# A change to a kernel

A Trainium2 kernel in raw Bass for eight cores. Each change is traced through the code before it is run; then its result is given, and at the end why.

## The inputs

From the reference program:

~~~python
D_MODEL = 1024
BATCH = 1
SEQ = 512
DEPTH = 1
CHUNK = 64
Q_BLOCK = 128
DSA_WIDTH = D_MODEL // 2
DSA_HEAD_DIM = 64
DSA_HEADS = DSA_WIDTH // DSA_HEAD_DIM
IDX_HEADS = 8
IDX_DIM = 64
TOPK_MAX = 256
HG_WIDTH = D_MODEL - DSA_WIDTH
HG_DK = 128
HG_HEADS = HG_WIDTH // HG_DK
HG_DV = HG_WIDTH // HG_HEADS
D_FF = ((8 * D_MODEL // 3 + 255) // 256) * 256
ALPHA = (2.0 * DEPTH) ** 0.25
BETA = (8.0 * DEPTH) ** -0.25
LN_EPS = 1e-5
RMS_EPS = 1e-6
SPLIT_SIZES = (DSA_WIDTH, DSA_WIDTH, DSA_WIDTH, IDX_HEADS * IDX_DIM, IDX_DIM, IDX_HEADS,
               HG_HEADS * HG_DK, HG_HEADS * HG_DK, HG_WIDTH, HG_WIDTH)
D_PROJ = sum(SPLIT_SIZES)
kernel_name = "hybrid_dsa_hgrn2_deepnorm_block"
_drawn_inputs = setup_inputs
def setup_inputs(seed: int = 0) -> dict:
    key = jax.random.key(seed)
    keys = jax.random.split(key, 16)
    f32 = jnp.float32
    x = jax.random.normal(keys[0], (BATCH, SEQ, D_MODEL), f32)
    col_scale = []
    for j, s in enumerate(SPLIT_SIZES):
        col_scale.append(jnp.full((s,), BETA if j in (2, 8) else 1.0, f32))
    col_scale = jnp.concatenate(col_scale)
    w_in = jax.random.normal(keys[1], (DEPTH, D_MODEL, D_PROJ), f32) * (D_MODEL ** -0.5) * col_scale
    w_out = jax.random.normal(keys[2], (DEPTH, D_MODEL, D_MODEL), f32) * (D_MODEL ** -0.5) * BETA
    hg_lb_logits = 0.1 * jax.random.normal(keys[3], (DEPTH + 1, HG_HEADS * HG_DK), f32)
    hg_norm_g = 1.0 + 0.02 * jax.random.normal(keys[4], (DEPTH, HG_WIDTH), f32)
    ln1_g = 1.0 + 0.02 * jax.random.normal(keys[5], (DEPTH, D_MODEL), f32)
    ln1_b = 0.02 * jax.random.normal(keys[6], (DEPTH, D_MODEL), f32)
    w_gate = jax.random.normal(keys[7], (DEPTH, D_MODEL, D_FF), f32) * (D_MODEL ** -0.5) * BETA
    w_up = jax.random.normal(keys[8], (DEPTH, D_MODEL, D_FF), f32) * (D_MODEL ** -0.5) * BETA
    w_down = jax.random.normal(keys[9], (DEPTH, D_FF, D_MODEL), f32) * (D_FF ** -0.5) * BETA
    ln2_g = 1.0 + 0.02 * jax.random.normal(keys[10], (DEPTH, D_MODEL), f32)
    ln2_b = 0.02 * jax.random.normal(keys[11], (DEPTH, D_MODEL), f32)
    return {"x": x, "w_in": w_in, "w_out": w_out, "hg_lb_logits": hg_lb_logits,
            "hg_norm_g": hg_norm_g, "ln1_g": ln1_g, "ln1_b": ln1_b, "w_gate": w_gate,
            "w_up": w_up, "w_down": w_down, "ln2_g": ln2_g, "ln2_b": ln2_b}
def setup_inputs(seed=0):
    import zlib
    import numpy as np
    out = dict(_drawn_inputs(seed))
    spreads = {}
    factors = {'hg_lb_logits': 3.249,
     'hg_norm_g': 8.0,
     'ln1_g': 2.694,
     'ln1_b': 2.732,
     'ln2_g': 2.921,
     'ln2_b': 2.83}
    for name, (base, spread) in spreads.items():
        noise = np.random.default_rng([zlib.crc32(name.encode()), seed]).standard_normal(out[name].shape)
        drawn = base * np.exp(spread * noise) if base else spread * noise
        out[name] = __import__('jax').numpy.asarray(drawn.astype(out[name].dtype))
    for name, factor in factors.items():
        out[name] = (out[name] * factor).astype(out[name].dtype)
    return out
~~~

## The kernel

This version passes the check below. Parts that the changes do not touch are left out, as marked.

~~~python
from contextlib import ExitStack
import concourse.bass as bass
from concourse import mybir
F32 = mybir.dt.float32
F32R = mybir.dt.float32r
I32 = mybir.dt.int32
ALU = mybir.AluOpType
ACT = mybir.ActivationFunctionType
CORES = 8
P = 128
SEQ, D = 512, 1024
OWN = SEQ // CORES
PRIOR = SEQ - OWN
TILES = SEQ // P
KT = D // P
HEADS, DH = 8, 64
PAIRS = HEADS // 2
TOPK = 128
HG = 4
CH = 64
PRIOR_CHUNKS = PRIOR // CH
# ... lines 22 to 25 left out
IDX_SCALE = (64 ** -0.5) * (8 ** -0.5)
# ... lines 27 to 29 left out
LEVELS = [32, 16, 8, 4, 2, 1]
NL = len(LEVELS)
# ... lines 32 to 34 left out
OWN_COLUMNS = ((1536, 2120), (0, 3656))
OUT_TILES = [4, 5, 6, 7, 0, 1, 2, 3]
# ... lines 37 to 44 stand in the diff
         + [("value", 3144, 0), ("value", 3144, 1)]
         + [("in", "dv", 1280, 256)]
         + [("out", i) for i in range(KT // 2)]
         + [("ffn", c, i) for c in range(len(CHUNKS)) for i in range(KT // ffn_tiles(c))]
# ... lines 49 to 54 stand in the diff
OUT0 = SLABS.index(("out", 0))
DOWN0 = SLABS.index(("down", 0))
# ... lines 57 to 63 stand in the diff
    if SLABS[m][:3] == ("in", "dk", 768):
        FREED.append((RING, DECAYED))
    if SLABS[m][:3] == ("in", "dv", 1024):
# ... lines 67 to 69 left out
    if SLABS[m][:3] == ("in", "dv", 1280):
        FREED += [(RING + 4 + i, m) for i in range(4)]
PLACES = RING + 8
def slot_of(n):
    return FREED[n][0]
def loaded(n):
    return 16 * sum(1 for m in range(1, n + 1) if slot_of(m) == slot_of(n))
# ... lines 77 to 82 stand in the diff
X1T_BANK = (7, 4, 2, 3)
AT_BANK = [2 * (h // 4) + h % 2 for h in range(HEADS)]
# ... lines 85 to 113 left out
def array_of(n):
    def name(m):
        kind = SLABS[m][0]
        return "ik" if SLABS[m][1] == "ik" else "in" if kind in ("own", "value") else kind
    return name(n), sum(1 for m in range(n) if name(m) == name(n))
def build(nc, xT, x_own, absent, columns, ln1_g, ln1_b, ln2_g, ln2_b, slabs, out):
    with ExitStack() as ctx:
        def sem(name):
            return ctx.enter_context(nc.semaphore(name))
        top = [16512]
        def at(name, shape, dt, offset):
            return nc.alloc_sbuf_tensor_at(name, shape, dt, offset=offset)
# ... lines 126 to 134 left out
        ident = keep("ident", [P, P])
        level_mask = keep("level_mask", [P, NL, CH // 2], I32)
        dist = keep("dist", [P, SEQ])
        gone = keep("gone", [P, SEQ])
# ... lines 139 to 146 left out
        iw2 = keep("iw2", [P, PAIRS])
# ... lines 148 to 151 left out
        chunk_sum = keep("chunk_sum", [P, HG, PRIOR_CHUNKS])
# ... lines 153 to 159 left out
        xT_hi = keep("xT_hi", [P, KT, SEQ], F32R)
        xT_lo = keep("xT_lo", [P, KT, SEQ], F32R)
        raw_at = top[0]
        ring = keep("ring", [P, RING, 2048])
# ... lines 164 to 169 stand in the diff
        kkT = keep("kkT", [P, HG, SEQ])
        G_at = top[0]
        GT = keep("GT", [P, HG, SEQ])
        yT_at = top[0]
# ... lines 174 to 181 left out
        ik2_at = top[0]
        ik2 = keep("ik2", [P, SEQ])
        score_at = top[0]
        score = keep("score", [P, SEQ])
        hq_at = top[0]
        hqT = keep("hqT", [P, HG, OWN])
        kk_own = keep("kk_own", [P, HG, OWN])
        G_own = keep("G_own", [P, HG, OWN])
        qgT = keep("qgT", [P, HG, OWN])
        AT_at = top[0]
        AT = keep("AT", [P, TILES, HG, OWN])
        AT_lo = at("AT_lo", [P, TILES, HG * OWN], F32R, AT_at)
        AT_hi = at("AT_hi", [P, TILES, HG * OWN], F32R, ik2_at)
        o_rms = keep("o_rms", [P, 2])
        hgT = keep("hgT", [P, HG, OWN])
        aT = keep("aT", [P, PAIRS, OWN])
        x_raw = at("x_raw", [P, KT, SEQ], F32, kk_at)
        keep_state = at("keep_state", [P, SEQ], F32, bm_at)
# ... lines 200 to 205 stand in the diff
        ik_hi = at("ik_hi", [P, SEQ], F32R, bm_at + 4096)
        iq_parts = at("iq_parts", [P, PAIRS, 2, OWN], F32R, bm_at + 6144)
        iq_hi = at("iq_hi", [P, PAIRS, OWN], F32R, score_at)
        own_n = at("own_n", [P, 512], F32, bm_at + 2048)
        x1 = at("x1", [P, 512], F32, hq_at + 2048)
# ... lines 211 to 220 left out
        ps = ctx.enter_context(nc.psum_tensor("ps", [P, 8, 512], F32))
        x_loaded = [sem(f"x_loaded{i}") for i in range(len(FIRST))]
        slab_loaded = [sem(f"slab_loaded{s}") for s in range(PLACES)]
        first_loaded = [sem(f"first_loaded{i}") for i in range(len(FIRST))]
# ... lines 225 to 230 stand in the diff
        unit_done, unit_out = sem("unit_done"), sem("unit_out")
        own_copied, own_ps, own_out = sem("own_copied"), sem("own_ps"), sem("own_out")
        iw_ready, ik_ready = sem("iw_ready"), sem("ik_ready")
        ik_hi_done, ik_lo_done, iq_step = sem("ik_hi_done"), sem("ik_lo_done"), sem("iq_step")
        idx_done, rel_done, acc_done, acc_shifted = (sem(s) for s in ("idx_done", "rel_done", "acc_done", "acc_shifted"))
        topk_step, mask_ready, mask_spread, bias_ready = (
            sem(s) for s in ("topk_step", "mask_ready", "mask_spread", "bias_ready"))
        lb_step, lb_exp = sem("lb_step"), sem("lb_exp")
        f_done, kk_done, ln_done, G_done = sem("f_done"), sem("kk_done"), sem("ln_done"), sem("G_done")
        suffix, own_kept, R_done, R_exp, kd_mul = (sem(s) for s in ("suffix", "own_kept", "R_done", "R_exp", "kd_mul"))
        prior_ps, prior_out = sem("prior_ps"), sem("prior_out")
        lev_sub, lev_exp, lev_mul, lev_ps, A_step = (
            sem(s) for s in ("lev_sub", "lev_exp", "lev_mul", "lev_ps", "A_step"))
        qg_exp, qg_mul = sem("qg_exp"), sem("qg_mul")
        A_hi_done, A_lo_done = sem("A_hi_done"), sem("A_lo_done")
# ... lines 246 to 253 left out
        stats_done, stats_spread = sem("stats_done"), sem("stats_spread")
        x1T_ps, x1T_act, x1T_dve, x1_step = sem("x1T_ps"), sem("x1T_act"), sem("x1T_dve"), sem("x1_step")
        silu_done, h_done, h_ps, hT_out = (sem(s) for s in ("silu_done", "h_done", "h_ps", "hT_out"))
        last_step, stored = sem("last_step"), sem("stored")
        block = ctx.enter_context(nc.Block())
        def raw(n):
            s = slot_of(n)
            return ring[:, s, :] if s < RING else more[s - RING][:]
# ... lines 262 to 276 stand in the diff
        @block.sync
        def _(sp):
            def load(n):
                before = FREED[n][1]
                if before == DECAYED:
                    sp.wait_ge(kd_mul, 1)
                elif before == LOGITS:
                    sp.wait_ge(qk_done, 2)
                elif before == TURNED:
                    sp.wait_ge(pT_done, PAIRS)
                elif before is not None:
                    wait_used(sp, before)
# ... lines 289 to 300 stand in the diff
            sp.dma_start(gone[0:OWN, :], absent.partition_broadcast(OWN).rearrange("p a s -> p (a s)")
                         ).then_inc(gone_loaded, 16)
            for n in range(OWN_SLABS[KT // 2], own_rows[0]):
                load(n)
            sp.wait_ge(lev_ps, 1)
            sp.dma_start(x1[:], x_own).then_inc(res_loaded, 16)
            for n in range(own_rows[0], parameters[0]):
                load(n)
            sp.wait_ge(unit_done, OF_KIND["y"][3] + 1)
            for t, v in ((g1, ln1_g), (b1, ln1_b), (g2, ln2_g), (b2, ln2_b)):
                for half in range(2):
                    sp.dma_start(t[OWN * half:OWN * (half + 1), :],
                                 v[:, 512 * half:512 * (half + 1)].partition_broadcast(OWN).rearrange("p a d -> p (a d)")
                                 ).then_inc(par_loaded, 16)
            for n in range(parameters[0], NS):
                load(n)
            sp.wait_ge(last_step, 2)
            sp.dma_start(out[:, 0:256], x1[:, 0:256]).then_inc(stored, 16)
            sp.wait_ge(stored, 32)
        @block.tensor
        def _(pe):
            mm, turn = nc.tensor.matmul, nc.tensor.transpose
            def three(o, a_hi, a_lo, b_hi, b_lo, first, end):
                mm(o, a_hi, b_hi, start=first, stop=False)
                mm(o, a_hi, b_lo, start=False, stop=False)
                return mm(o, a_lo, b_hi, start=False, stop=end)
            def keep_warm(count):
                for _ in range(count):
# ... lines 329 to 343 stand in the diff
                if kind == "y":
                    pe.wait_ge(A_lo_done, 1)
                    for part in range(2):
                        for i in range(TILES):
                            c = slice(i * 512 + (2 * u + part) * P, i * 512 + (2 * u + part + 1) * P)
                            last = three(ps[:, j % 2, 256 * part:256 * part + 256], hi[:, c], lo[:, c],
# ... lines 350 to 358 stand in the diff
                        for kt in range(KT):
                            c = slice(kt * 256, kt * 256 + 256)
                            last = three(ps[:, j % 2, 256 * part:256 * part + 256], xT_hi[:, kt, i * P:(i + 1) * P],
                                         xT_lo[:, kt, i * P:(i + 1) * P], hi[:, c], lo[:, c], kt == 0, kt == KT - 1)
                else:
                    for kt in tiles:
                        c = slice((2 * kt + u) * P, (2 * kt + u + 1) * P)
                        last = three(ps[:, j % 2, :], hi[:, c], lo[:, c], xT_hi[:, kt, :], xT_lo[:, kt, :],
                                     kt == 0, kt == KT - 1)
                if KT - 1 in tiles:
# ... lines 369 to 389 stand in the diff
                    for half in range(2):
                        last = mm(ps[OWN * half:OWN * (half + 1), o_bank, 0:cols], stationary,
                                  raw(n)[:, (2 * kk + half) * cols:(2 * kk + half + 1) * cols],
                                  start=first and kk == 0, stop=end and kk == len(rows) - 1)
                last.then_inc(slab_used, 1)
            def own_products(p, parts=range(KT // 2)):
# ... lines 396 to 401 stand in the diff
            def own_turned(p):
                pe.wait_ge(own_copied, p + 1)
                if p:
                    pe.wait_ge(own_out, HQ + 1)
                for g in range(4):
                    last = turn(ps[:, 3, g * P:(g + 1) * P], own_n[:, g * P:(g + 1) * P], ident[:])
                last.then_inc(own_ps, 1)
            def four_heads(keys, h0, done):
                for h in range(h0, h0 + 4):
                    a, b = DH * (h % 2), OWN * AT_HALF[h]
                    last = mm(ps[b:b + OWN, 4 + AT_BANK[h], :], own_q[a:a + DH, h // 2, :], keys(a, h // 2),
# ... lines 413 to 433 left out
            def levels():
# ... lines 435 to 439 left out
                for l, m in enumerate(LEVELS):
                    bank, c = (6, 256 + 128 * l) if l < 2 else (7, 128 * (l - 2))
                    for h in range(HG):
                        X = E[:, l, h, :]
# ... lines 444 to 480 left out
            def weighted_values(g):
                pe.wait_ge(pT_out, 2 * (g // 2) + 2)
                bank = 4 if g < 2 else 7
                pe.wait_ge(masked, 1 if g < 2 else PAIRS)
                pe.wait_ge(unit_out, OF_KIND["dv"][1 if g < 2 else 3] + 1)
                for j in range(TILES):
                    for h in (2 * g, 2 * g + 1):
                        b, q = OWN * (h % 2), OWN * AT_HALF[h]
                        last = mm(ps[b:b + OWN, bank, (g % 2) * OWN:(g % 2 + 1) * OWN], vN[:, j, h * DH:(h + 1) * DH],
                                  pT[:, AT_BANK[h], j, q:q + OWN], start=(j == 0), stop=(j == TILES - 1))
                last.then_inc(pv_done, 1)
            def mix(i):
# ... lines 493 to 496 left out
                    pe.wait_ge(aT_out, i - 1)
                beside(MIX_BANK, OUT0 + i, 512, [(hgT if i < 2 else aT)[:, kt % 4, :] for kt in OUT_TILES[2 * i:2 * i + 2]],
# ... lines 499 to 516 stand in the diff
            unit(dk[3])
            unit(dv[0])
# ... lines 519 to 555 left out
            def turn_hidden(c):
# ... lines 557 to 559 left out
                for b in range(CHUNKS[c][1] // P):
                    last = turn(ps[:, 4 + c % 2, OWN * b:OWN * (b + 1)], h_n[OWN:P, c % 2, b * P:(b + 1) * P],
# ... lines 562 to 573 left out
        def _(act):
            def cp(o, i, scale=1.0):
                return nc.scalar.activation(o, i, ACT.Copy, scale=scale)
# ... lines 577 to 609 stand in the diff
                    c = 256 * (g // 2)
                    if g == 0:
                        act.wait_ge(mask_ready, 1)
                    cp(vN[:, 2 * u:2 * u + 2, c:c + 256], src.rearrange("p (i f) -> p i f", i=2)).then_inc(unit_out, 1)
                else:
                    cp(yT[:, 2 * g:2 * g + 2, :], src.rearrange("p (i f) -> p i f", i=2)).then_inc(unit_out, 1)
            def own_copy(p):
                wait_used(act, OWN_SLABS[(p + 1) * KT // 2 - 1])
# ... lines 618 to 622 left out
            def to_heads(p, scale):
# ... lines 624 to 626 left out
                cp(own_q[:], turned_of(p), scale).then_inc(own_out, 1)
            def exps(g):
                act.wait_ge(masked, g + 1)
                nc.scalar.activation(probs[:, g, :], probs[:, g, :], ACT.Exp, bias=nmax[:, g:g + 1], scale=-1.0,
                                     accum_out=rsum[:, g:g + 1]).then_inc(exp_done, 1)
# ... lines 632 to 653 stand in the diff
                    act.wait_ge(acc_done, g - 1)
# ... lines 655 to 667 stand in the diff
            nc.scalar.activation(qgT[:], G_own[:], ACT.Exp).then_inc(qg_exp, 1)
            own_copy(1)
            act.wait_ge(lev_sub, 2 * NL)
            nc.scalar.activation(E[:], E[:], ACT.Exp).then_inc(lev_exp, 1)
            out_of(dk[2])
# ... lines 673 to 682 stand in the diff
            cp(AT[0:OWN, 3, :, :].rearrange("p h t -> p (h t)"), ps[0:OWN, 5, 256:512]).then_inc(prior_out, 1)
            act.wait_ge(prior_out, 1)
# ... lines 685 to 698 stand in the diff
            turned_p(1)
            wait_used(act, VALUE0 + 1)
            for g in range(2):
                last = nc.scalar.activation(o_sq[:, g, :], ps[:, 6, g * P:(g + 1) * P], ACT.Square,
                                            accum_out=o_rms[:, g:g + 1])
            last.then_inc(sq_done, 1)
# ... lines 705 to 754 left out
            act.dma_start(out[:, 256:512], x1[:, 256:512]).then_inc(stored, 16)
        @block.vector
        def _(dve):
# ... lines 758 to 766 stand in the diff
                                ).then_inc(lo_done, 1)
            V.memset(eps_ln[:], LN_EPS)
            V.memset(eps_rms[:], RMS_EPS)
# ... lines 770 to 784 stand in the diff
            V.tensor_tensor(lb_e[:], lb_l, lb_m[:].unsqueeze(1).broadcast_to([P, 2, HG]), ALU.subtract).then_inc(lb_step, 1)
            dve.wait_ge(lb_exp, 1)
            V.tensor_tensor(lb_m[:], lb_e[:, 0, :], lb_e[:, 1, :], ALU.add).then_inc(lb_step, 1)
            dve.wait_ge(lb_step, 3)
            V.reciprocal(lb_m[:], lb_m[:]).then_inc(lb_step, 1)
            dve.wait_ge(lb_step, 4)
# ... lines 791 to 803 stand in the diff
            dve.wait_ge(iq_step, 1)
            for odd in range(2):
                rows = slice(OWN * odd, OWN * (odd + 1))
# ... lines 807 to 813 stand in the diff
                if g == 0:
                    ins = V.tensor_scalar(acc[:], rel[:, 0, :], iw2[:, 0:1], None, ALU.mult)
                else:
                    dve.wait_ge(acc_done, g)
                    ins = V.scalar_tensor_tensor(out=acc[:], in0=rel[:, g % 2, :], scalar=iw2[:, g:g + 1], in1=acc[:],
                                                 op0=ALU.mult, op1=ALU.add)
                ins.then_inc(acc_done, 1)
            dve.wait_ge(acc_shifted, 1)
            dve.wait_ge(consts_ready, 1)
            V.tensor_tensor(score[0:OWN, :], acc[0:OWN, :], half_sum[0:OWN, :], ALU.add).then_inc(topk_step, 1)
            dve.wait_ge(topk_step, 1)
            dve.wait_ge(gone_loaded, 16)
            V.scalar_tensor_tensor(out=score[0:OWN, :], in0=gone[0:OWN, :], scalar=NEG, in1=score[0:OWN, :],
# ... lines 827 to 832 stand in the diff
                    dve.wait_ge(topk_step, t + 2)
                    if t % 2 == 0:
                        V.max(out=top8[0:OWN, :], in_=score[0:OWN, :]).then_inc(topk_step, 1)
                    else:
# ... lines 837 to 889 stand in the diff
                V.tensor_tensor_reduce(out=probs[:, g, :], in0=ps[:, 4 + g, :], in1=probs[:, g, :], scale=-1.0,
                                       scalar=3.0e38, op0=ALU.add, op1=ALU.min, accum_out=nmax[:, g:g + 1]
                                       ).then_inc(masked, 1)
            for g in range(PAIRS):
                dve.wait_ge(exp_done, g + 1)
# ... lines 895 to 901 stand in the diff
                                ).then_inc(o_normed, 1)
            dve.wait_ge(o_turned, 1)
            dve.wait_ge(hg_scaled, HG)
            V.tensor_tensor(hgT[:].rearrange("p h t -> p (h t)"), ps[:, 6, 256:512],
                            hgT[:].rearrange("p h t -> p (h t)"), ALU.mult).then_inc(r_step, 1)
            def residual(s):
                wait_used(dve, (OUT0 + KT // 2, NS)[s] - 1)
# ... lines 909 to 953 left out
        def _(pool):
# ... lines 955 to 974 left out
            g.tensor_tensor(xo[:], xT_hi[:, :, PRIOR:SEQ].bitcast(F32), xT_lo[:, :, PRIOR:SEQ].bitcast(F32), ALU.add
                            ).then_inc(xo_ready, 1)
            then(g.iota(dist[:], pattern=[[-1, SEQ]], base=PRIOR, channel_multiplier=1,
                        allow_small_or_imprecise_dtypes=True))
            then(g.tensor_scalar(dist[OWN:P, :], dist[OWN:P, :], -float(OWN), None, ALU.add))
            then(g.tensor_scalar(score[:], dist[:], 0.0, None, ALU.max))
            then(g.tensor_scalar(dist[:], dist[:], -1.0, 0.0, ALU.mult, ALU.max))
# ... lines 982 to 988 stand in the diff
                g.tensor_scalar(kkT[:, h, :], GT[:, h, :], -1.0, 1.0, ALU.mult, ALU.add).then_inc(kk_done, 1)
            G4 = GT[:].rearrange("p h (c t) -> p h c t", t=CH)
            pool.wait_ge(suffix, PRIOR_CHUNKS)
            pool.wait_ge(own_kept, 2)
            for h in range(HG):
# ... lines 994 to 999 stand in the diff
                ref = G1[:, :, m - 1:m].broadcast_to([P, HG * CH // (2 * m), m])
                g.tensor_tensor(e1, ref, G1, ALU.subtract).then_inc(lev_sub, 1)
                g.tensor_tensor(e2, G2, ref, ALU.subtract).then_inc(lev_sub, 1)
            pool.wait_ge(R_exp, 1)
            g.tensor_tensor(kkT[:, :, 0:PRIOR], GT[:, :, 0:PRIOR], kkT[:, :, 0:PRIOR], ALU.mult).then_inc(kd_mul, 1)
# ... lines 1005 to 1031 left out
    shared.update((k, np.ascontiguousarray(v)) for k, v in rows.items())
# ... lines 1033 to 1039 left out
        own = tokens[OWN * c:OWN * (c + 1)]
# ... lines 1041 to 1051 left out
~~~

## The check

Each version is built for the chip and then run in the instruction-level simulator with its race detector on. The run must end, and the outputs must be finite and agree with the reference within bounds. A version can fail by a data race, a semaphore race, a deadlock, NaN or inf, wrong values, a read of memory that it has not written, or a refusal by the build. The simulator fills memory that was never written with NaN and refuses most reads of bytes that still belong to an earlier tile.

## Change 1, to the kernel above

~~~diff
--- before.py
+++ after.py
@@ -37,8 +37,8 @@
 FFN_TILES = [0, 1, 4, 5, 2, 3, 6, 7]
 def ffn_tiles(c):
     return 2 * 512 // CHUNKS[c][1]
-SLABS = ([("in", "hf", 2632, 256), ("in", "ik", 2048, 72)]
-         + [("own", 0, 0), ("own", 0, 1), ("in", "hf", 2888, 256), ("own", 0, 2), ("own", 0, 3)]
+SLABS = ([("value", 2632, 0), ("value", 2632, 1), ("in", "ik", 2048, 72)]
+         + [("own", 0, i) for i in range(KT // 2)]
          + [("in", "dk", 512, 256)]
          + [("own", 1, i) for i in range(KT // 2)]
          + [("in", "dk", 768, 256), ("in", "dv", 1024, 256), ("x", "y", 0, 256), ("x", "y", 1, 256)]
@@ -49,6 +49,7 @@
          + [("down", q) for q in range(FT // 2)])
 NS = len(SLABS)
 NDOWN = FT // 2
+HF_SLABS = [0, 1]
 SPLIT = [n for n, s in enumerate(SLABS) if s[0] in ("in", "x")]
 OWN_SLABS = [n for n, s in enumerate(SLABS) if s[0] == "own"]
 VALUE0 = SLABS.index(("value", 3144, 0))
@@ -57,7 +58,7 @@
 FFN_SLABS = [[n for n, s in enumerate(SLABS) if s[:2] == ("ffn", c)] for c in range(len(CHUNKS))]
 RING = 11
 DECAYED, LOGITS, TURNED = "decayed", "logits", "turned"
-USED = sorted(range(NS), key=lambda n: n + 2.5 * (n == SPLIT[2]))
+USED = list(range(NS))
 FREED = [(s, None) for s in range(RING)]
 for m in USED:
     FREED.append((FREED[m][0], m))
@@ -77,6 +78,7 @@
 UNITS = [(k, u, SLABS[n][1]) for k, n in enumerate(SPLIT) for u in range(2 if SLABS[n][3] == 256 else 1)]
 OF_KIND = {kind: [j for j, v in enumerate(UNITS) if v[2] == kind] for _, _, kind in UNITS}
 NU = len(UNITS)
+IK_BANK, IW_BANK = 4, 5
 MIX_BANK, DOWN_BANK = 5, 6
 FIRST = [(0, 1), (1, 2), (2, 4), (4, 6), (6, 8)]
 PIECE_OF = [i for i, (a, b) in enumerate(FIRST) for _ in range(a, b)]
@@ -164,6 +166,7 @@
         ring_lo = at("ring_lo", [P, RING, 2048], F32R, raw_at)
         w_hi_at = top[0]
         w_hi = keep("w_hi", [P, 2, 2048], F32R)
+        w_hi_flat = w_hi[:].rearrange("p k c -> p (k c)")
         xo_at = top[0]
         xo = keep("xo", [P, KT, OWN])
         kk_at = top[0]
@@ -200,6 +203,7 @@
         rel = at("rel", [P, 2, SEQ], F32, v_at)
         acc = at("acc", [P, SEQ], F32, v_at + 4096)
         half_sum = at("half_sum", [P, SEQ], F32, v_at + 6144)
+        ik_w = at("ik_w", [P, KT * P], F32R, yT_at)
         E = at("E", [P, NL, HG, OWN], F32, yT_at)
         pT = at("pT", [P, PAIRS, TILES, P], F32, kk_at)
         ik_lo = at("ik_lo", [P, SEQ], F32R, ik2_at)
@@ -225,6 +229,7 @@
         first_hi, first_lo = sem("first_hi"), sem("first_lo")
         small_loaded, gone_loaded, res_loaded, par_loaded = (
             sem(s) for s in ("small_loaded", "gone_loaded", "res_loaded", "par_loaded"))
+        hf_done, hf_out, iw_done = sem("hf_done"), sem("hf_out"), sem("iw_done")
         hi_done, lo_done, slab_used = sem("hi_done"), sem("lo_done"), sem("slab_used")
         const_step, ident_ready, consts_ready = sem("const_step"), sem("ident_ready"), sem("consts_ready")
         xT_hi_done, xT_lo_done, xo_ready = (sem(s) for s in ("xT_hi_done", "xT_lo_done", "xo_ready"))
@@ -262,15 +267,19 @@
         def wait_slab(eng, n):
             eng.wait_ge(slab_loaded[slot_of(n)], loaded(n))
         def wait_used(eng, n):
-            if n in SPLIT:
+            if n in HF_SLABS:
+                eng.wait_ge(hf_done, HG)
+            elif n in SPLIT:
                 eng.wait_ge(unit_done, sum(1 for k, _, _ in UNITS if SPLIT[k] <= n))
             else:
-                eng.wait_ge(slab_used, sum(1 for m in range(n + 1) if m not in SPLIT))
+                eng.wait_ge(slab_used, sum(1 for m in range(n + 1) if m not in SPLIT and m not in HF_SLABS))
         def ik_raw(n):
             return raw(n)[:, 0:KT * 72].rearrange("p (k c) -> p k c", c=72)[:, :, 0:DH]
         def ik_parts(w):
-            v = w[:, 0:KT * P].rearrange("p (k c) -> p k c", c=P)
+            v = w.rearrange("p (k c) -> p k c", c=P)
             return v[:, :, 0:DH], v[:, :, DH:P]
+        def unit_bank(j):
+            return IK_BANK if UNITS[j][2] == "ik" else j % 2
         def blocks(t, m):
             v = t.rearrange("p h (b t) -> p (h b) t", t=2 * m)
             return v[:, :, 0:m], v[:, :, m:2 * m]
@@ -289,12 +298,12 @@
                 name, row = array_of(n)
                 size = slabs[name].shape[2]
                 sp.dma_start(raw(n)[:, 0:size], slabs[name][row]).then_inc(slab_loaded[slot_of(n)], 16)
-            first = slabs[array_of(0)[0]][0]
+            name, row = array_of(0)
             for i, (a, b) in enumerate(FIRST):
-                sp.dma_start(raw(0)[:, 256 * a:256 * b], first[:, 256 * a:256 * b]).then_inc(first_loaded[i], 16)
+                c = slice(512 * (a % 4), 512 * (a % 4 + b - a))
+                sp.dma_start(raw(a // 4)[:, c], slabs[name][row + a // 4][:, c]).then_inc(first_loaded[i], 16)
                 sp.dma_start(x_raw[:, a:b, :], xT[:, a:b, :]).then_inc(x_loaded[i], 16)
             sp.dma_start(small_t[:], columns).then_inc(small_loaded, 16)
-            load(1)
             own_rows, parameters = ([n for n, f in enumerate(FREED[:NS]) if f[1] == e] for e in (LOGITS, VALUE0 + 1))
             for n in range(2, OWN_SLABS[KT // 2]):
                 load(n)
@@ -329,15 +338,10 @@
                     mm(ps[:, 1, 0:P], ident[:], ident[:], start=True, stop=True)
             def unit(j, tiles=range(KT)):
                 k, u, kind = UNITS[j]
-                n = SPLIT[k]
-                s = slot_of(n)
-                if kind == "ik":
-                    wait_slab(pe, n)
-                    pe.wait_ge(xo_ready, 1)
-                    for kt in range(KT):
-                        mm(ps[0:OWN, 4, 0:8], xo[:, kt, :], raw(n)[:, kt * 72 + DH:kt * 72 + 72],
-                           start=kt == 0, stop=kt == KT - 1)
-                pe.wait_ge(lo_done, k)
+                s = slot_of(SPLIT[k])
+                pe.wait_ge(lo_done, k + 1)
+                if kind == "dk":
+                    pe.wait_ge(hf_out, HG)
                 if j >= 2:
                     pe.wait_ge(unit_out, j - 1)
                 hi, lo = w_hi[:, k % 2, :], ring_lo[:, s, :]
@@ -350,9 +354,9 @@
                                          AT_hi[:, i, :], AT_lo[:, i, :], i == 0, i == TILES - 1)
                 elif kind == "ik":
                     for kt in range(KT):
-                        both = hi[:, kt * P:(kt + 1) * P]
-                        mm(ps[:, j % 2, :], both, xT_hi[:, kt, :], start=kt == 0, stop=False)
-                        last = mm(ps[:, j % 2, :], both, xT_lo[:, kt, :], start=False, stop=kt == KT - 1)
+                        both = ik_w[:, kt * P:(kt + 1) * P]
+                        mm(ps[:, IK_BANK, :], both, xT_hi[:, kt, :], start=kt == 0, stop=False)
+                        last = mm(ps[:, IK_BANK, :], both, xT_lo[:, kt, :], start=False, stop=kt == KT - 1)
                 elif kind == "dv":
                     for part in range(2):
                         i = 2 * u + part
@@ -369,21 +373,30 @@
                     last.then_inc(unit_done, 1)
             def first_units():
                 for kt in range(KT):
-                    for u in range(2):
-                        c = slice((2 * kt + u) * P, (2 * kt + u + 1) * P)
-                        if u == 0:
-                            pe.wait_ge(first_hi, PIECE_OF[kt] + 1)
-                            pe.wait_ge(xT_hi_done, kt + 1)
-                        mm(ps[:, u, :], w_hi[:, 0, c], xT_hi[:, kt, :], start=kt == 0, stop=False)
-                    for u in range(2):
-                        c = slice((2 * kt + u) * P, (2 * kt + u + 1) * P)
-                        if u == 0:
-                            pe.wait_ge(first_lo, PIECE_OF[kt] + 1)
-                            pe.wait_ge(xT_lo_done, kt + 1)
-                        mm(ps[:, u, :], ring_lo[:, 0, c], xT_hi[:, kt, :], start=False, stop=False)
-                        last = mm(ps[:, u, :], w_hi[:, 0, c], xT_lo[:, kt, :], start=False, stop=kt == KT - 1)
+                    c = [slice(512 * kt + P * h, 512 * kt + P * (h + 1)) for h in range(HG)]
+                    low = ring_lo[:, kt // 4, :]
+                    cl = [slice(512 * (kt % 4) + P * h, 512 * (kt % 4) + P * (h + 1)) for h in range(HG)]
+                    pe.wait_ge(first_hi, PIECE_OF[kt] + 1)
+                    pe.wait_ge(xT_hi_done, kt + 1)
+                    if kt < KT - 1:
+                        for h in range(HG):
+                            mm(ps[:, h, :], w_hi_flat[:, c[h]], xT_hi[:, kt, :], start=kt == 0, stop=False)
+                    pe.wait_ge(first_lo, PIECE_OF[kt] + 1)
+                    pe.wait_ge(xT_lo_done, kt + 1)
+                    for h in range(HG):
                         if kt == KT - 1:
-                            last.then_inc(unit_done, 1)
+                            mm(ps[:, h, :], w_hi_flat[:, c[h]], xT_hi[:, kt, :], start=False, stop=False)
+                        mm(ps[:, h, :], low[:, cl[h]], xT_hi[:, kt, :], start=False, stop=False)
+                        last = mm(ps[:, h, :], w_hi_flat[:, c[h]], xT_lo[:, kt, :], start=False, stop=kt == KT - 1)
+                        if kt == KT - 1:
+                            last.then_inc(hf_done, 1)
+            def index_weights():
+                wait_slab(pe, SPLIT[0])
+                pe.wait_ge(xo_ready, 1)
+                for kt in range(KT):
+                    last = mm(ps[0:OWN, IW_BANK, 0:8], xo[:, kt, :], raw(SPLIT[0])[:, kt * 72 + DH:kt * 72 + 72],
+                              start=kt == 0, stop=kt == KT - 1)
+                last.then_inc(iw_done, 1)
             def beside(o_bank, n, cols, rows, first, end):
                 wait_slab(pe, n)
                 for kk, stationary in enumerate(rows):
@@ -396,6 +409,8 @@
                 pe.wait_ge(xo_ready, 1)
                 if p:
                     pe.wait_ge(own_copied, p)
+                else:
+                    pe.wait_ge(hf_out, HG)
                 for i in parts:
                     beside(2, OWN_SLABS[p * KT // 2 + i], 512, [xo[:, kt, :] for kt in (2 * i, 2 * i + 1)],
                            i == 0, i == KT // 2 - 1)
@@ -499,18 +514,15 @@
                        i == 0, i == KT // 2 - 1)
             pe.wait_ge(ident_ready, 1)
             keep_warm(7)
-            hf, dk, dv, y = (OF_KIND[kind] for kind in ("hf", "dk", "dv", "y"))
+            dk, dv, y = (OF_KIND[kind] for kind in ("dk", "dv", "y"))
             first_units()
             unit(OF_KIND["ik"][0])
-            own_products(0, range(0, 3))
-            unit(hf[2], range(0, 4))
-            own_products(0, range(3, 4))
-            unit(hf[2], range(4, KT))
+            index_weights()
+            own_products(0)
+            unit(dk[0])
             own_turned(0)
-            unit(hf[3])
+            unit(dk[1])
             index()
-            unit(dk[0])
-            unit(dk[1])
             own_products(1)
             unit(dk[2])
             own_turned(1)
@@ -577,33 +589,33 @@
             def split_hi(k):
                 n = SPLIT[k]
                 wait_slab(act, n)
-                if k >= 2:
+                if k >= 3:
                     wait_used(act, SPLIT[k - 2])
+                elif k:
+                    act.wait_ge(hf_done, HG)
                 if SLABS[n][1] == "ik":
-                    ins = cp(ik_parts(w_hi[:, k % 2, :])[0], ik_raw(n))
+                    ins = cp(ik_parts(ik_w[:])[0], ik_raw(n))
                 else:
                     ins = cp(w_hi[:, k % 2, :], raw(n))
                 ins.then_inc(hi_done, 1)
             for i, (a, b) in enumerate(FIRST):
-                cols = slice(256 * a, 256 * b)
+                cols = slice(512 * (a % 4), 512 * (a % 4 + b - a))
                 act.wait_ge(first_loaded[i], 16)
-                cp(w_hi[:, 0, cols], raw(0)[:, cols]).then_inc(first_hi, 1)
+                cp(w_hi[:, a // 4, cols], raw(a // 4)[:, cols]).then_inc(first_hi, 1)
                 act.wait_ge(x_loaded[i], 16)
                 for kt in range(a, b):
                     cp(xT_hi[:, kt, :], x_raw[:, kt, :]).then_inc(xT_hi_done, 1)
-            split_hi(1)
+            split_hi(0)
             act.wait_ge(lb_step, 2)
             nc.scalar.activation(lb_e[:], lb_e[:], ACT.Exp).then_inc(lb_exp, 1)
             def out_of(j):
                 k, u, kind = UNITS[j]
                 act.wait_ge(unit_done, j + 1)
                 g = OF_KIND[kind].index(j)
-                src = ps[:, j % 2, :]
+                src = ps[:, unit_bank(j), :]
                 if kind == "ik":
-                    cp(ik2[0:OWN, :], ps[0:OWN, j % 2, :])
-                    cp(half_sum[0:OWN, :], ps[OWN:P, j % 2, :]).then_inc(unit_out, 1)
-                elif kind == "hf":
-                    nc.scalar.activation(kkT[:, g, :], src, ACT.Sigmoid).then_inc(unit_out, 1)
+                    cp(ik2[0:OWN, :], src[0:OWN, :])
+                    cp(half_sum[0:OWN, :], src[OWN:P, :]).then_inc(unit_out, 1)
                 elif kind == "dk":
                     cp(kT[:, g, :], src).then_inc(unit_out, 1)
                 elif kind == "dv":
@@ -632,22 +644,27 @@
             def turned_p(g):
                 act.wait_ge(pT_done, g + 1)
                 cp(pT[:, g, :, :].rearrange("p j q -> p (j q)"), ps[:, 2 + g % 2, :]).then_inc(pT_out, 1)
-            hf, dk, dv, y = (OF_KIND[kind] for kind in ("hf", "dk", "dv", "y"))
-            out_of(hf[0])
-            out_of(hf[1])
-            split_hi(2)
+            dk, dv, y = (OF_KIND[kind] for kind in ("dk", "dv", "y"))
+            for h in range(HG):
+                act.wait_ge(hf_done, h + 1)
+                nc.scalar.activation(kkT[:, h, :], ps[:, h, :], ACT.Sigmoid).then_inc(hf_out, 1)
             out_of(OF_KIND["ik"][0])
+            act.wait_ge(iw_done, 1)
             for half in range(2):
-                last = cp(iw2[OWN * half:OWN * (half + 1), :], ps[0:OWN, 4, half:8:2], IDX_SCALE)
+                last = cp(iw2[OWN * half:OWN * (half + 1), :], ps[0:OWN, IW_BANK, half:8:2], IDX_SCALE)
             last.then_inc(iw_ready, 1)
             act.wait_ge(ik_ready, 2)
             cp(ik_hi[:], ik2[:]).then_inc(ik_hi_done, 1)
+            split_hi(1)
+            for h in range(HG):
+                act.wait_ge(kk_done, h + 1)
+                nc.scalar.activation(GT[:, h, :], GT[:, h, :], ACT.Ln).then_inc(ln_done, 1)
             own_copy(0)
-            out_of(hf[2])
+            out_of(dk[0])
             to_heads(IQ, 1.0)
             cp(hqT[:], turned_of(HQ)).then_inc(own_out, 1)
-            split_hi(3)
-            out_of(hf[3])
+            split_hi(2)
+            out_of(dk[1])
             for g in range(PAIRS):
                 act.wait_ge(idx_done, g + 1)
                 if g >= 2:
@@ -655,13 +672,7 @@
                 nc.scalar.activation(rel[:, g % 2, :], ps[:, 4 + g, :], ACT.Relu).then_inc(rel_done, 1)
             act.wait_ge(acc_done, PAIRS)
             cp(half_sum[0:OWN, :], acc[OWN:P, :]).then_inc(acc_shifted, 1)
-            split_hi(4)
-            for h in range(HG):
-                act.wait_ge(kk_done, h + 1)
-                nc.scalar.activation(GT[:, h, :], GT[:, h, :], ACT.Ln).then_inc(ln_done, 1)
-            out_of(dk[0])
-            out_of(dk[1])
-            split_hi(5)
+            split_hi(3)
             act.wait_ge(R_done, HG)
             nc.scalar.activation(GT[:, :, 0:PRIOR], GT[:, :, 0:PRIOR], ACT.Exp).then_inc(R_exp, 1)
             act.wait_ge(own_kept, 2)
@@ -673,10 +684,8 @@
             to_heads(DQ, DH ** -0.5)
             nc.scalar.activation(hgT[:], turned_of(HGATE), ACT.Silu).then_inc(own_out, 1)
             out_of(dk[3])
-            split_hi(6)
+            split_hi(4)
             out_of(dv[0])
-            act.wait_ge(mask_ready, 2)
-            cp(gone[OWN:P, :], gone[0:OWN, :]).then_inc(mask_spread, 1)
             act.wait_ge(prior_ps, 1)
             cp(AT[:, 0:2, :, :].rearrange("p i h t -> p (i h t)"), ps[:, 4, :])
             cp(AT[:, 2, :, :].rearrange("p h t -> p (h t)"), ps[:, 5, 0:256])
@@ -685,14 +694,16 @@
             act.wait_ge(A_step, 1 + NL)
             cp(AT_hi[:], AT[:].rearrange("p i h t -> p i (h t)")).then_inc(A_hi_done, 1)
             out_of(dv[1])
-            split_hi(7)
+            split_hi(5)
+            act.wait_ge(mask_ready, 2)
+            cp(gone[OWN:P, :], gone[0:OWN, :]).then_inc(mask_spread, 1)
             out_of(y[0])
             exps(0)
             exps(1)
             out_of(y[1])
             exps(2)
             exps(3)
-            split_hi(8)
+            split_hi(6)
             out_of(y[2])
             out_of(y[3])
             turned_p(0)
@@ -758,9 +769,9 @@
             V = nc.vector
             def split_lo(k):
                 n = SPLIT[k]
-                dve.wait_ge(hi_done, k)
+                dve.wait_ge(hi_done, k + 1)
                 if SLABS[n][1] == "ik":
-                    hi, lo = ik_parts(w_hi[:, k % 2, :])
+                    hi, lo = ik_parts(ik_w[:])
                     V.tensor_tensor(lo, ik_raw(n), hi.bitcast(F32), ALU.subtract).then_inc(lo_done, 1)
                     return
                 V.tensor_tensor(ring_lo[:, slot_of(n), :], raw(n), w_hi[:, k % 2, :].bitcast(F32), ALU.subtract
@@ -770,15 +781,15 @@
             for h in range(HEADS):
                 V.memset(neg_slope[OWN * AT_HALF[h]:OWN * AT_HALF[h] + OWN, AT_BANK[h]:AT_BANK[h] + 1], -(2.0 ** -(h + 1)))
             for i, (a, b) in enumerate(FIRST):
-                cols = slice(256 * a, 256 * b)
+                cols = slice(512 * (a % 4), 512 * (a % 4 + b - a))
                 dve.wait_ge(first_hi, i + 1)
-                V.tensor_tensor(ring_lo[:, 0, cols], raw(0)[:, cols], w_hi[:, 0, cols].bitcast(F32), ALU.subtract
+                V.tensor_tensor(ring_lo[:, a // 4, cols], raw(a // 4)[:, cols], w_hi[:, a // 4, cols].bitcast(F32), ALU.subtract
                                 ).then_inc(first_lo, 1)
                 for kt in range(a, b):
                     dve.wait_ge(xT_hi_done, kt + 1)
                     V.tensor_tensor(xT_lo[:, kt, :], x_raw[:, kt, :], xT_hi[:, kt, :].bitcast(F32), ALU.subtract
                                     ).then_inc(xT_lo_done, 1)
-            split_lo(1)
+            split_lo(0)
             dve.wait_ge(small_loaded, 16)
             V.tensor_tensor(lb_m[:], lb_l[:, 0, :], lb_l[:, 1, :], ALU.max).then_inc(lb_step, 1)
             dve.wait_ge(lb_step, 1)
@@ -791,13 +802,30 @@
             V.tensor_tensor(lb[:], lb_e[:, 0, :], lb_m[:], ALU.mult).then_inc(lb_step, 1)
             dve.wait_ge(lb_step, 5)
             V.tensor_scalar(one_lb[:], lb[:], -1.0, 1.0, ALU.mult, ALU.add).then_inc(lb_step, 1)
-            split_lo(2)
             dve.wait_ge(unit_out, OF_KIND["ik"][0] + 1)
             V.tensor_tensor(ik2[OWN:P, :], ik2[0:OWN, :], half_sum[0:OWN, :], ALU.add).then_inc(ik_ready, 1)
             dve.wait_ge(ik_ready, 1)
             V.tensor_tensor(ik2[0:OWN, :], ik2[0:OWN, :], half_sum[0:OWN, :], ALU.add).then_inc(ik_ready, 1)
             dve.wait_ge(ik_hi_done, 1)
             V.tensor_tensor(ik_lo[:], ik2[:], ik_hi[:].bitcast(F32), ALU.subtract).then_inc(ik_lo_done, 1)
+            split_lo(1)
+            G4 = GT[:].rearrange("p h (c t) -> p h c t", t=CH)
+            for h in range(HG):
+                dve.wait_ge(ln_done, h + 1)
+                dve.wait_ge(consts_ready, 1)
+                V.tensor_tensor_scan(out=GT[:, h, :], data0=keep_state[:], data1=GT[:, h, :], initial=0.0,
+                                     op0=ALU.mult, op1=ALU.add).then_inc(G_done, 1)
+            dve.wait_ge(G_done, HG)
+            V.tensor_copy(G_own[:], GT[:, :, PRIOR:SEQ]).then_inc(own_kept, 1)
+            dve.wait_ge(kk_done, HG)
+            V.tensor_copy(kk_own[:], kkT[:, :, PRIOR:SEQ]).then_inc(own_kept, 1)
+            for t, c in enumerate(reversed(range(PRIOR_CHUNKS))):
+                if t == 0:
+                    ins = V.tensor_copy(chunk_sum[:, :, c], G4[:, :, c, CH - 1])
+                else:
+                    dve.wait_ge(suffix, t)
+                    ins = V.tensor_tensor(chunk_sum[:, :, c], chunk_sum[:, :, c + 1], G4[:, :, c, CH - 1], ALU.add)
+                ins.then_inc(suffix, 1)
             dve.wait_ge(own_out, IQ + 1)
             dve.wait_ge(consts_ready, 1)
             V.tensor_copy(iq_hi[:], own_q[:]).then_inc(iq_step, 1)
@@ -807,7 +835,7 @@
                 V.tensor_copy(iq_parts[0:OWN, :, odd, :], iq_hi[rows, :, :]).then_inc(iq_step, 1)
                 V.tensor_tensor(iq_parts[OWN:P, :, odd, :], own_q[rows, :, :], iq_hi[rows, :, :].bitcast(F32), ALU.subtract
                                 ).then_inc(iq_step, 1)
-            split_lo(3)
+            split_lo(2)
             dve.wait_ge(iw_ready, 1)
             for g in range(PAIRS):
                 dve.wait_ge(rel_done, g + 1)
@@ -827,6 +855,23 @@
                                    op0=ALU.mult, op1=ALU.add).then_inc(topk_step, 1)
             dve.wait_ge(topk_step, 2)
             V.tensor_scalar(gone[0:OWN, :], gone[0:OWN, :], FAR, None, ALU.mult).then_inc(mask_ready, 1)
+            def spread_levels():
+                dve.wait_ge(lev_ps, 1)
+                V.copy_predicated(out=AT[OWN:P, TILES - 1, :, :],
+                                  mask=ident[OWN:P, OWN:P].bitcast(I32).unsqueeze(1).broadcast_to([OWN, HG, OWN]),
+                                  data=ps[OWN:P, 6, 0:256].rearrange("p (h t) -> p h t", t=OWN)).then_inc(A_step, 1)
+                for l, m in enumerate(LEVELS):
+                    bank, c = (6, 256 + 128 * l) if l < 2 else (7, 128 * (l - 2))
+                    dve.wait_ge(A_step, l + 1)
+                    dst = AT[OWN:P, TILES - 1, :, :].rearrange("p h (b t) -> p h b t", t=2 * m)[:, :, :, m:2 * m]
+                    msk = level_mask[OWN:P, l, :].rearrange("p (b t) -> p b t", t=m).unsqueeze(1
+                          ).broadcast_to([OWN, HG, CH // (2 * m), m])
+                    src = ps[OWN:P, bank, c:c + 128].rearrange("p (h b t) -> p h b t", h=HG, t=m)
+                    V.copy_predicated(out=dst, mask=msk, data=src).then_inc(A_step, 1)
+            def low_scores():
+                dve.wait_ge(A_hi_done, 1)
+                V.tensor_tensor(AT_lo[:], AT[:].rearrange("p i h t -> p i (h t)"), AT_hi[:].bitcast(F32), ALU.subtract
+                                ).then_inc(A_lo_done, 1)
             taken = [0]
             def select_keys(count):
                 for t in range(taken[0], min(taken[0] + count, TOPK // 4)):
@@ -837,53 +882,24 @@
                         V.match_replace(out=score[0:OWN, :], in_to_replace=top8[0:OWN, :], in_values=score[0:OWN, :],
                                         imm_value=TAKEN).then_inc(topk_step, 1)
                 taken[0] += count
-            select_keys(6)
-            G4 = GT[:].rearrange("p h (c t) -> p h c t", t=CH)
-            for h in range(HG):
-                dve.wait_ge(ln_done, h + 1)
-                dve.wait_ge(consts_ready, 1)
-                V.tensor_tensor_scan(out=GT[:, h, :], data0=keep_state[:], data1=GT[:, h, :], initial=0.0,
-                                     op0=ALU.mult, op1=ALU.add).then_inc(G_done, 1)
+            split_lo(3)
+            select_keys(21)
             split_lo(4)
-            split_lo(5)
-            dve.wait_ge(G_done, HG)
-            V.tensor_copy(G_own[:], GT[:, :, PRIOR:SEQ]).then_inc(own_kept, 1)
-            dve.wait_ge(kk_done, HG)
-            V.tensor_copy(kk_own[:], kkT[:, :, PRIOR:SEQ]).then_inc(own_kept, 1)
-            for t, c in enumerate(reversed(range(PRIOR_CHUNKS))):
-                if t == 0:
-                    ins = V.tensor_copy(chunk_sum[:, :, c], G4[:, :, c, CH - 1])
-                else:
-                    dve.wait_ge(suffix, t)
-                    ins = V.tensor_tensor(chunk_sum[:, :, c], chunk_sum[:, :, c + 1], G4[:, :, c, CH - 1], ALU.add)
-                ins.then_inc(suffix, 1)
+            select_keys(7)
+            spread_levels()
+            select_keys(2)
+            low_scores()
             select_keys(TOPK)
             dve.wait_ge(topk_step, 2 + TOPK // 4)
             dve.wait_ge(mask_ready, 1)
             V.tensor_scalar(score[0:OWN, :], score[0:OWN, :], TAKEN, FAR, ALU.not_equal, ALU.mult).then_inc(bias_ready, 1)
             dve.wait_ge(bias_ready, 1)
             V.tensor_tensor(gone[0:OWN, :], score[0:OWN, :], gone[0:OWN, :], ALU.add).then_inc(mask_ready, 1)
-            split_lo(6)
-            dve.wait_ge(lev_ps, 1)
-            V.copy_predicated(out=AT[OWN:P, TILES - 1, :, :],
-                              mask=ident[OWN:P, OWN:P].bitcast(I32).unsqueeze(1).broadcast_to([OWN, HG, OWN]),
-                              data=ps[OWN:P, 6, 0:256].rearrange("p (h t) -> p h t", t=OWN)).then_inc(A_step, 1)
-            for l, m in enumerate(LEVELS):
-                bank, c = (6, 256 + 128 * l) if l < 2 else (7, 128 * (l - 2))
-                dve.wait_ge(A_step, l + 1)
-                dst = AT[OWN:P, TILES - 1, :, :].rearrange("p h (b t) -> p h b t", t=2 * m)[:, :, :, m:2 * m]
-                msk = level_mask[OWN:P, l, :].rearrange("p (b t) -> p b t", t=m).unsqueeze(1
-                      ).broadcast_to([OWN, HG, CH // (2 * m), m])
-                src = ps[OWN:P, bank, c:c + 128].rearrange("p (h b t) -> p h b t", h=HG, t=m)
-                V.copy_predicated(out=dst, mask=msk, data=src).then_inc(A_step, 1)
-            dve.wait_ge(A_hi_done, 1)
-            V.tensor_tensor(AT_lo[:], AT[:].rearrange("p i h t -> p i (h t)"), AT_hi[:].bitcast(F32), ALU.subtract
-                            ).then_inc(A_lo_done, 1)
             dve.wait_ge(mask_spread, 1)
             for g in range(PAIRS):
                 V.scalar_tensor_tensor(out=probs[:, g, :], in0=dist[:], scalar=neg_slope[:, g:g + 1], in1=gone[:],
                                        op0=ALU.mult, op1=ALU.add).then_inc(bias_ready, 1)
-            split_lo(7)
+            split_lo(5)
             for g in range(PAIRS):
                 dve.wait_ge(qk_done, g // 2 + 1)
                 dve.wait_ge(bias_ready, 2 + g)
@@ -895,7 +911,7 @@
                 V.reciprocal(rinv[:, g:g + 1], rsum[:, g:g + 1]).then_inc(rinv_done, 1)
                 dve.wait_ge(rinv_done, g + 1)
                 V.tensor_scalar(probs[:, g, :], probs[:, g, :], rinv[:, g:g + 1], None, ALU.mult).then_inc(normed, 1)
-            split_lo(8)
+            split_lo(6)
             dve.wait_ge(rms_done, 1)
             for g in range(2):
                 V.tensor_scalar(o_n[:, g, :], ps[:, 6, g * P:(g + 1) * P], o_rms[:, g:g + 1], None, ALU.mult
@@ -982,7 +998,7 @@
             g.tensor_tensor(dist[:], dist[:], score[:], ALU.add).then_inc(consts_ready, 1)
             pool.wait_ge(lb_step, 6)
             for h in range(HG):
-                pool.wait_ge(unit_out, OF_KIND["hf"][h] + 1)
+                pool.wait_ge(hf_out, h + 1)
                 g.tensor_scalar(GT[:, h, :], kkT[:, h, :], one_lb[:, h:h + 1], lb[:, h:h + 1], ALU.mult, ALU.add
                                 ).then_inc(f_done, 1)
                 pool.wait_ge(f_done, h + 1)
@@ -994,6 +1010,7 @@
                 g.tensor_tensor(G4[:, h, 0:PRIOR_CHUNKS, :],
                                 chunk_sum[:, h, :].unsqueeze(2).broadcast_to([P, PRIOR_CHUNKS, CH]),
                                 G4[:, h, 0:PRIOR_CHUNKS, :], ALU.subtract).then_inc(R_done, 1)
+            pool.wait_ge(lo_done, 4)
             for l, m in enumerate(LEVELS):
                 G1, G2 = blocks(G_own[:], m)
                 e1, e2 = blocks(E[:, l, :, :], m)
~~~

### Trace

1. The diff, hunk by hunk.
- `SLABS`: the two hf slabs become `("value", 2632, 0)` and `("value", 2632, 1)` at indices 0 and 1; ik moves to 2.
- `HF_SLABS` is new; `USED` becomes plain order, so slot reuse in `FREED` changes.
- `IK_BANK, IW_BANK = 4, 5`; `unit_bank`.
- `w_hi_flat` views `w_hi`; `ik_w` lies at `yT_at`, 4096 bytes.
- Semaphores `hf_done`, `hf_out`, `iw_done`; `wait_used` changes its counts.
- Sync: the first DMAs cover slabs 0 and 1 on `first_loaded`; `load(1)` is removed.
- PE: `unit` waits move to `k + 1`; `first_units` fills banks 0 to 3; `index_weights` is new; order is changed.
- ACT: hi splits are renumbered, sigmoids come from banks 0 to 3, Ln is earlier, the mask spread is later.
- DVE: lo splits are renumbered, scans are earlier, `spread_levels` and `low_scores` go inside key selection.
- Pool: waits `hf_out` and a new `lo_done` 4.

2. Indices. With `KT` = 8: 0 and 1 value, 2 ik, 3 to 6 own 0, 7 dk 512, 8 to 11 own 1, 12 dk 768, 13 dv 1024, 14 and 15 y, 16 and 17 value, 18 dv 1280. So `SPLIT = [2, 7, 12, 13, 14, 15, 18]`, k = 0 to 6, and units are j = 0 ik, 1 to 4 dk, 5 and 6 dv, 7 to 10 y, 11 and 12 dv. The `split_hi` and `split_lo` calls run 0 to 6, seven of each. The counts agree. `VALUE0` looks up 3144 and still finds index 16.

3. The first slabs. Is the piece arithmetic right? Piece (0,1) is columns 0:512 of slot 0, (2,4) is 1024:2048 of slot 0, (4,6) is 0:1024 of slot 1, (6,8) is 1024:2048 of slot 1. PE reads `512 * kt + P * h` in `w_hi_flat`; kt = 4 gives 2048, the start of `w_hi[:, 1]`. kt = 7 reads `ring_lo[:, 1]` at 1536. Each kt waits for its piece by `PIECE_OF[kt] + 1`. The host packing of a value slab is left out. The DMA and the reads agree on four rows of 512 columns.

4. PSUM at the start. Do banks 0 to 3 collide with later use? `own_products(0)` on bank 2 and every dk unit wait `hf_out >= HG`; `own_turned(0)` on bank 3 follows that wait on PE. ACT reads bank h only after `hf_done >= h + 1`, and PE by then writes other banks. The ik unit writes bank 4 and `index_weights` bank 5. For reuse, dk[0] is j = 1, bank 1; dk[1] is j = 2, bank 0, waiting `unit_out >= 1`; dk[2] is j = 3, bank 1, waiting `unit_out >= 2`, which dk[0]'s copy supplies. These close.

5. `w_hi` and aliases. `split_hi(1)` and `split_hi(2)` overwrite halves 1 and 0 after `hf_done >= HG`; `split_hi(3)` waits for `SPLIT[1]`, the previous user of half 1. `x_raw` takes 16384 bytes, exactly `kkT` plus `GT`, so `ik_w` at `yT_at` starts beyond it. The sigmoids write `kkT` after PE waited `xT_lo_done` 8, hence after the last read of `x_raw`. `E` overwrites `ik_w` only after Pool's `lo_done` 4, which needs `hi_done` 4, and `split_hi(3)` waits `unit_done >= 3`, so the ik unit has finished. Closed.

6. Ring reuse. `FREED` starts with slots 0 to 10. The loop's m = 0 appends `FREED[11] = (0, 0)`, m = 1 appends `FREED[12] = (1, 1)`, m = 2 appends `FREED[13] = (2, 2)`. None of the conditionals applies to those slabs. `load(11)` and `load(12)` both wait `hf_done >= 4`, after PE's last read of slots 0 and 1, so the overwrite itself is ordered.

7. What value does `slab_loaded[1]` reach? The unchanged function is `return 16 * sum(1 for m in range(1, n + 1) if slot_of(m) == slot_of(n))`. Its range skips slab 0 alone, because that slab arrives on `first_loaded`. Slab 1 now also arrives on `first_loaded[i]`, and `load(1)` is gone; sync's loop begins with `range(2, OWN_SLABS[KT // 2])`, that is 2 to 7.
- n = 2: slot 2, only m = 2, target 16, one load. Good.
- n = 11: slot 0, only m = 11 in 1..11, target 16. Good.
- n = 12: slot 1, m = 1 and m = 12, target 32. Only `load(12)` has incremented `slab_loaded[1]`, by 16.
So `wait_slab` for slab 12 asks for 32 where 16 stands. The Trainium skill's "DMA: Bandwidth & Descriptors" gives no further increment than the one requested at completion, here 16.

8. Can a later slot-1 load supply the missing 16? The next one is appended at m = 12: `FREED[23] = (FREED[12][0], 12)`. `load(23)` first runs `wait_used(sp, 12)`, and 12 is `SPLIT[2]`, so it needs `unit_done >= 5`, both units of slab 12. Those need `pe.wait_ge(lo_done, 3)`. DVE's `split_lo(2)` waits `hi_done >= 3`, and that increment is ACT's `split_hi(2)`, whose first act is `wait_slab(act, 12)` with 32. The circle is closed: ACT waits for sync's second load, which waits for PE, which waits for DVE, which waits for ACT. No slot-1 load lies between 12 and 23, since no other entry before 23 copies `FREED[1]` or `FREED[12]`.

9. Is `split_hi(2)` reached? It follows `cp(hqT[:], turned_of(HQ))` and precedes `out_of(dk[1])`. Slabs 0 to 11 have correct targets; own products, dk[0] and the early scans depend on those. Pool's Ln inputs need `hf_out` and `lb_step` 6, both available. ACT therefore stops there on every schedule, with the index relus and everything behind them unissued.

10. The moved DVE blocks. `AT_hi` at `ik2_at` has 4 × 256 × 4 = 4096 bytes; `ik2` takes 2048 and `score` the next 2048, so `AT_hi` covers `score`. ACT writes `AT_hi` after `A_step >= 1 + NL`, now signalled by `spread_levels()` after 28 selection steps, and `low_scores()` comes before `select_keys(TOPK)`, which still reads and rewrites `score`. Formerly the whole selection preceded the levels on DVE. That is a second fault: a race, and damaged scores. ACT reaches this copy only after `split_hi(2)`, `out_of(dk[2])` and `split_hi(4)`, so the stop of step 8 comes first.

11. Weighing. The certain and earliest fault is the semaphore target for slab 12: `loaded(12)` is 32 while `slab_loaded[1]` stays at 16. The overlap of `AT_hi` with the live `score` lies behind it and is not reached. The forecast is a deadlock, with ACT stuck in `split_hi(2)` and PE, DVE, Pool and sync held behind it.

Verdict before the run: it deadlocks (chance of passing: 2 in 100).

### Result

The version failed with a data race.

~~~text
RaceCondition: Single-core race (core 0)
WRITE(ring_73) without proper synchronization with prior op READ(ring_73) which is PE instruction #120, but this WRITE is only synchronized with PE instructions through #119. The current op is SDMA packets on HWDGE queue of SP (qSPDynamicHW) engines 0,1,2,3,4,5,6,7,8,9,10,11,12,13,14,15 (#23 on engine 0).
Prior Instruction I-414 :  PE Matmult wait:S[xo_ready]>=1 out=[dt.float32@ps_set+2560:[[4096, 64], [1, 8]]] in=[dt.float32@ring_73_set+4160:[[22528, 128], [1, 8]], dt.float32@xo_76_set:[[512, 128], [1, 64]]] start_tensor_calc=True stop_tensor_calc=False tile_size=(128, 64) tile_position=(0, 0) 
Current Instruction I-158 :  SP DMACopy wait:S[unit_done]>=1 out=[dt.float32@ring_73_set+4096:[[22528, 128], [1, 2048]]] in=[dt.float32@in_w_in_set+3145728:[[2048, 128], [1, 2048]]] queue=qSPDynamicHW mode=Copy oob_is_err=True cce_op=AluOpType.bypass single_packet=False ant_dge_precooked=True  update:S[slab_loaded2]+=16
~~~

## Trying a fix

SP #23 on engine 0 refills ring slot 2 (`load(13)`) after `unit_done>=1`. Only PE through #119 is then ordered; PE #120, the first product of `index_weights`, reads that slot from +4160, weight columns 64 to 71. The change moved this read from before the ik unit's increment to after it. A repair must make the slot's refill wait for `iw_done`; `wait_used` does so and keeps the new order. The same kind of slip, a reuse whose last reader moved, stands where `AT_hi` covers `score`: its copy must wait for `mask_ready` 2, with `low_scores()` behind that increment. Step 7's miscount must go too: `loaded` must skip both slabs of `HF_SLABS`, or slab 12 waits for 32 against 16.

~~~diff
--- before.py
+++ after.py
@@ -75,5 +75,5 @@
     return FREED[n][0]
 def loaded(n):
-    return 16 * sum(1 for m in range(1, n + 1) if slot_of(m) == slot_of(n))
+    return 16 * sum(1 for m in range(len(HF_SLABS), n + 1) if slot_of(m) == slot_of(n))
 UNITS = [(k, u, SLABS[n][1]) for k, n in enumerate(SPLIT) for u in range(2 if SLABS[n][3] == 256 else 1)]
 OF_KIND = {kind: [j for j, v in enumerate(UNITS) if v[2] == kind] for _, _, kind in UNITS}
@@ -272,4 +272,6 @@
             elif n in SPLIT:
                 eng.wait_ge(unit_done, sum(1 for k, _, _ in UNITS if SPLIT[k] <= n))
+                if n == SPLIT[0]:
+                    eng.wait_ge(iw_done, 1)
             else:
                 eng.wait_ge(slab_used, sum(1 for m in range(n + 1) if m not in SPLIT and m not in HF_SLABS))
@@ -693,4 +695,5 @@
             act.wait_ge(prior_out, 1)
             act.wait_ge(A_step, 1 + NL)
+            act.wait_ge(mask_ready, 2)
             cp(AT_hi[:], AT[:].rearrange("p i h t -> p i (h t)")).then_inc(A_hi_done, 1)
             out_of(dv[1])
@@ -889,5 +892,4 @@
             spread_levels()
             select_keys(2)
-            low_scores()
             select_keys(TOPK)
             dve.wait_ge(topk_step, 2 + TOPK // 4)
@@ -896,4 +898,5 @@
             dve.wait_ge(bias_ready, 1)
             V.tensor_tensor(gone[0:OWN, :], score[0:OWN, :], gone[0:OWN, :], ALU.add).then_inc(mask_ready, 1)
+            low_scores()
             dve.wait_ge(mask_spread, 1)
             for g in range(PAIRS):
~~~

`iw_done` orders the refill behind all eight weight products, and these need only slab 2 and `xo_ready`. Slab 12 then asks for 16. DVE reaches `mask_ready` 2 without the `AT_hi` copy, so ACT's added wait closes no visible circle, and `low_scores()` follows on both sides. The risk lies in left-out PE waits and in aliases of buffers that are now written earlier. Chance of passing: 72 in 100.

The patched version passed the check.

The pass confirms the five edits together, not each alone; the deadlock and the `score` overlap never showed in a run. The patched version was not run on a chip. The patch cures the refill fault. The kept `unit_done` wait is redundant, and `low_scores()` loses its place inside key selection; ACT's `dv[1]` copy and `split_hi(5)` now follow `mask_ready` 2. "these need only slab 2 and `xo_ready`" is false: they also queue behind the ik unit. "A repair must make the slot's refill wait for `iw_done`" is too strong: calling `index_weights()` ahead of the ik unit would put the products under `unit_done` again, but would give up the new order.

## Why change 1 failed

The rule comes from the message and the code: a buffer that one engine's compute reads may be refilled by a DMA that another engine issues only after a count that is raised by its last reader or by work ordered after that reader. Before the change, `unit` issued the weight products ahead of the ik products on the same PE queue, so the unit's `unit_done` covered them.

`iw_done` sits on the last of the moved products, and the Trainium skill's "TensorE: Matmul & The Clock Gate" says MATMULs end in program order, so one increment covers all eight.

A chip is exposed too: `index_weights()` may still wait for `xo_ready` while the DMA lands, and nothing orders them. Wrong index weights there were not run.

The trace in hindsight. Step 6 is true in what it says but stopped short. It wrote down `FREED[13] = (2, 2)` and then closed the reuse of slots 0 and 1 only. Step 4 visited `index_weights` for its PSUM bank and never asked who frees the raw slab it reads. The added call order `unit(OF_KIND["ik"][0])`, then `index_weights()`, shows the loss.

The arithmetic of steps 7 and 8 holds. The deadlock was not run, however, and step 11 wrongly called it earliest, so its forecast missed the race that stopped the run. `load(13)` needs `unit_done >= 1` alone, which comes before the own products that ACT needs to reach `split_hi(2)`.

The patched version has neither fault that the trace named. `range(len(HF_SLABS), n + 1)` makes `loaded(12)` 16, and `AT_hi` keeps its place over `score` but is written only after `mask_ready` 2, which follows the last read of `score`.

To carry over. When a change moves reads of a ring buffer past the instruction whose semaphore frees that slot, find the slot's next load and check that its wait covers the moved reads. Do this for every reused slot before ranking a later deadlock as the first failure.
